# A change to a kernel

A Trainium2 kernel in Tile. Each change is traced through the code before it is run; then its result is given, and at the end why.

## The inputs

From the reference program:

~~~python
D_MODEL = 1024
BATCH = 1
SEQ = 512
DEPTH = 2
DEC_BATCH = 8
DEC_SEQ = 4
PAST_LEN = 2048
PAGE_SIZE = 128
HEAD_DIM = 64
SB_HEADS = 4
SB_WIDTH = SB_HEADS * HEAD_DIM
FOX_HEADS = 4
FOX_WIDTH = FOX_HEADS * HEAD_DIM
SSM_HEADS = 8
SSM_HEAD_DIM = 64
SSM_INNER = SSM_HEADS * SSM_HEAD_DIM
SSM_GROUPS = 2
SSM_STATE = 128
SSM_CONV = 4
SSM_CONV_DIM = SSM_INNER + 2 * SSM_GROUPS * SSM_STATE
SSM_CHUNK = 128
Q_BLOCK = 128
N_BRANCH = 3
FFN_HIDDEN = 4 * D_MODEL
RMS_EPS = 1e-6
NEG_INF = -1e30
DT_MIN = 0.001
DT_MAX = 0.1
SPLIT_SIZES = (SB_WIDTH, SB_WIDTH, SB_WIDTH, FOX_WIDTH, FOX_WIDTH, FOX_WIDTH, FOX_HEADS,
               SSM_INNER, SSM_CONV_DIM, SSM_HEADS, N_BRANCH * D_MODEL)
IN_WIDTH = sum(SPLIT_SIZES)
kernel_name = 'hybrid_stickbreak_ssd_fox_step'
~~~

The reference program's inputs, by name, type and shape:

~~~text
x_prompt: float32 [1, 512, 1024]
x_sample: float32 [8, 4, 1024]
cache_sb_k: float32 [2, 160, 128, 4, 64]
cache_sb_v: float32 [2, 160, 128, 4, 64]
cache_fox_k: float32 [2, 160, 128, 4, 64]
cache_fox_v: float32 [2, 160, 128, 4, 64]
cache_fox_logf: float32 [2, 160, 128, 4]
state_ssm: float32 [2, 8, 8, 64, 128]
state_conv: float32 [2, 8, 3, 1024]
page_table: int32 [8, 16]
norm1_g: float32 [2, 1024]
w_in: float32 [2, 1024, 6156]
b_forget: float32 [2, 4]
conv_w: float32 [2, 4, 1024]
conv_b: float32 [2, 1024]
dt_bias: float32 [2, 8]
a_log: float32 [2, 8]
d_skip: float32 [2, 8]
ssm_norm_g: float32 [2, 512]
w_sb_out: float32 [2, 256, 1024]
w_ssm_out: float32 [2, 512, 1024]
w_fox_out: float32 [2, 256, 1024]
w_o: float32 [2, 1024, 1024]
norm2_g: float32 [2, 1024]
w_up: float32 [2, 1024, 4096]
w_down: float32 [2, 4096, 1024]
final_norm_g: float32 [1024]
~~~

## The kernel

This version passes the check below. Parts that the changes do not touch are left out, as marked.

~~~python
from contextlib import ExitStack
import numpy as np
import concourse.bass as bass
import concourse.tile as tile
from concourse import mybir
F32 = mybir.dt.float32
F32R = mybir.dt.float32r
I32 = mybir.dt.int32
AF = mybir.ActivationFunctionType
OP = mybir.AluOpType
AX = mybir.AxisListType
PSUM = bass.MemoryType.PSUM
DRAM = bass.MemoryType.DRAM
P = 128
D = 1024
KD = D // P
DEPTH = 2
NP = 512
NB = 8
NQ = 4
NS = NB * NQ
T = NP + NS
TH = T // 2
PAST = 2048
PAGE = 128
NPG = PAST // PAGE
HD = 64
HALF = 4 * T
NEG = -1e30
CLAMP = 40.0
EPS = 1e-6
COL_SB = 0
COL_FX = 768
COL_F = 1536
COL_Z = 1540
COL_XBC = 2052
COL_DT = 3076
COL_GATE = 3084
LR = NP + 3 + 7 * NB
LA = LR - 3
FFN = 4096
COUNT = None
def _constants():
    cols, parts, at = {}, [], 0
    def add(name, a):
        nonlocal at
        b = np.zeros((P, a.shape[1]), np.float32)
        b[:a.shape[0]] = a
        cols[name] = (at, at + a.shape[1])
        parts.append(b)
        at += a.shape[1]
# ... lines 52 to 64 left out
    sb = own & (tq[None, :] < q[:, None])
    fx = own & (tq[None, :] <= q[:, None])
# ... lines 67 to 82 left out
    add("rep", np.tile(np.eye(P).reshape(P, 4, 1, 32), (1, 1, 4, 1)).reshape(P, 512))
    return np.ascontiguousarray(np.concatenate(parts, 1)), cols
def _trunk(ctx, tc, i, o, cc):
    nc = tc.nc
    mm, act, dve, pool = nc.tensor.matmul, nc.scalar, nc.vector, nc.gpsimd
    NPOOL = i["cache_sb_k"].shape[1]
    cst = ctx.enter_context(tc.tile_pool(name="cst", bufs=1))
    wp = ctx.enter_context(tc.tile_pool(name="wp", bufs=2))
    hp = ctx.enter_context(tc.tile_pool(name="hp", bufs=12))
    kvp = ctx.enter_context(tc.tile_pool(name="kvp", bufs=4))
    tr = ctx.enter_context(tc.tile_pool(name="tr", bufs=5))
    sm = ctx.enter_context(tc.tile_pool(name="sm", bufs=2))
    ps = ctx.enter_context(tc.tile_pool(name="ps", bufs=1, space=PSUM))
    dr = ctx.enter_context(tc.tile_pool(name="dr", bufs=2, space=DRAM))
    def half(dtype=F32):
        return hp.tile([P, HALF], dtype, tag="half", name="half")
    def blocks(t, n=4):
        return t[:, :n * T].rearrange("p (k t) -> p k t", t=T)
    class Feat:
        def __init__(self, n=KD, dtype=F32):
            self.n = n
            self.tiles = [blocks(half(dtype)) for _ in range(n // 4)]
        def at(self, k, t0, t1):
            return self.tiles[k // 4][:, k % 4, t0:t1]
    class View:
        def __init__(self, ap):
            self.ap, self.n = ap, ap.shape[1]
        def at(self, k, t0, t1):
            return self.ap[:, k, t0:t1]
    def kv():
        return kvp.tile([P, 2048], F32, tag="kv", name="kv")
    def trt():
        return tr.tile([P, 512], F32, tag="tr", name="tr")
    def gt():
        return tr.tile([P, TH], F32, tag="gt", name="gt", bufs=4)
    def rawt():
        return tr.tile([P, LR], F32, tag="raw", name="raw", bufs=2)
    BANKS = {"g": 3, "z": 2, "t": 1, "o": 1, "s": 1}
    def bank(tag):
        return ps.tile([P, 512], F32, tag=tag, name=tag, bufs=BANKS[tag])
    def weave(*streams):
        live = [[0, n, g] for g, n in streams]
        while live:
            s_ = min(live, key=lambda e: e[0] / e[1])
            s_[0] += 1
            try:
                next(s_[2])
            except StopIteration:
                if COUNT is not None:
                    COUNT.append((s_[2].__name__, s_[1], s_[0] - 1))
                live.remove(s_)
    def run(g):
        for _ in g:
            pass
    def chain(*gs):
        for g in gs:
            yield from g
    act.preload_act_table_set("natural_log_exp_and_others")
    C = cst.tile([P, cc["reset"][0]], F32, name="C")
    nc.scalar.dma_start(C, i["consts"][:, :cc["reset"][0]])
    def cv(name, rows=P):
        a, b = cc[name]
        return C[:rows, a:b]
    ident, ones = cv("ident"), cv("ones")
# ... lines 147 to 152 left out
    at = 0
# ... lines 154 to 163 left out
    PC = cst.tile([P, P], F32, name="PC")
# ... lines 165 to 167 left out
    def pc(name, l, k):
        c = pcol[name, l] + k
        return PC[:, c:c + 1]
    DSK = cst.tile([P, DEPTH, 4], F32, name="DSK")
    FB = cst.tile([64, DEPTH, 2], F32, name="FB")
    dve.memset(FB, 0.0)
    with nc.allow_non_contiguous_dma(reason="per-head parameters"):
# ... lines 175 to 182 left out
        ptk = sm.tile([P, 2], I32, name="ptk")
        ptv = sm.tile([P, NB], I32, name="ptv")
        ptl = sm.tile([P, 1], I32, name="ptl")
# ... lines 186 to 193 left out
    epsb = cst.tile([P, 1], F32, name="epsb")
    dve.memset(epsb, EPS)
    sgnb = cst.tile([64, DEPTH], F32, name="sgnb")
    mulc = cst.tile([64, DEPTH], F32, name="mulc")
# ... lines 198 to 202 left out
    for l in range(DEPTH):
        per = []
        for name, src, w, per_page, base in (("k", ptk, 2, 32, "kbase"), ("v", ptv, NB, 32, "vbase"),
                                             ("l", ptl, 1, 1, None)):
            f = sm.tile([P, w], F32, name="idxf" + name)
# ... lines 208 to 211 left out
            n = cst.tile([P, w], I32, name=f"idx{name}{l}")
# ... lines 213 to 217 left out
    lrows = i["cache_fox_logf"].rearrange("l n s h -> (l n) (s h)")
    def gather(dst, rows, index, off):
        nc.gpsimd.indirect_dma_start(dst, None, rows, bass.IndirectOffsetOnAxis(ap=index, axis=0),
                                     element_offset=off)
    def halves():
        return ((0, 0, TH), (1, TH, T))
    def split(hi, lo, src):
        act.copy(hi, src)
        dve.tensor_tensor(lo, src, hi.bitcast(F32), op=OP.subtract)
    def wsplit(raw, kb, n):
        hi = wp.tile([P, kb, n], F32R, tag="wh", name="wh")
        lo = wp.tile([P, kb, n], F32R, tag="wl", name="wl")
        split(hi, lo, raw)
        return hi, lo
    def wslab(src, kb, n):
        raw = wp.tile([P, kb, n], F32, tag="wr", name="wr", bufs=3)
        nc.sync.dma_start(raw, src.rearrange("(k p) c -> p k c", p=P))
        return wsplit(raw, kb, n)
    def unit(w, c0, x, s, tag="g"):
        hi, lo = w
        kb = hi.shape[1]
        t0, t1 = s * TH, (s + 1) * TH
        acc = bank(tag)[:, :TH]
        for k in range(kb):
            wh = hi[:, k, c0:c0 + P]
            mm(acc, wh, x[0].at(k, t0, t1), start=k == 0, stop=False)
            mm(acc, wh, x[1].at(k, t0, t1), start=False, stop=False)
        for k in range(kb):
            mm(acc, lo[:, k, c0:c0 + P], x[0].at(k, t0, t1), start=False, stop=k == kb - 1)
        return acc
    def sigmoid(out, src):
        dve.tensor_scalar(out, src, -CLAMP, None, op0=OP.max)
        act.activation(out, out, AF.Exp, scale=-1.0)
        act.activation(out, out, AF.Ln, bias=1.0)
        dve.scalar_tensor_tensor(out, out, -1.0, src, op0=OP.mult, op1=OP.min)
        act.activation(out, out, AF.Exp)
    def softplus(out, src, hold=None):
        dve.tensor_scalar(out, src, CLAMP, None, op0=OP.min)
        act.activation(out, out, AF.Exp)
        act.activation(out, out, AF.Ln, bias=1.0)
        dve.tensor_tensor(out, out, src, op=OP.max)
    def rstd(rb, ssq, scale, n):
        acc = bank("g")[:, :n]
        mm(acc, ones, ssq)
        act.activation(rb, acc, AF.Ln, scale=scale, bias=epsb)
        act.activation(rb, rb, AF.Exp, scale=-0.5)
    def sumsq(ssq, x, k, s):
        src = x.at(k, s * TH, (s + 1) * TH)
        if k == 0:
            act.activation(ssq, src, AF.Square)
        else:
            q = gt()
            act.activation(q, src, AF.Square)
            dve.tensor_tensor(ssq, ssq, q, op=OP.add)
    def norm(x, gname, l, ssqs):
        h = Feat(dtype=F32R), Feat(dtype=F32R)
        for s, t0, t1 in halves():
            rb = gt()
            rstd(rb, ssqs[s], 1.0 / D, TH)
            for k in range(KD):
                u = gt()
                dve.scalar_tensor_tensor(u, x.at(k, t0, t1), pc(gname, l, k), rb, op0=OP.mult, op1=OP.mult)
                split(h[0].at(k, t0, t1), h[1].at(k, t0, t1), u)
        return h
    def ssq_tiles():
        return [sm.tile([P, TH], F32, tag="ssq", name="ssq") for _ in range(2)]
# ... lines 284 to 296 left out
    for e in range(4):
        z = cst.tile([P, P], F32, name=f"pq{e}")
        dve.memset(z, 0.0)
        pq.append(z)
    def qkv(res, l, col, h, ko, vo):
        t = half()
        q = t[:, :2 * NP].rearrange("p (c t) -> p c t", t=NP)
        kT = t[:, 2 * NP:2 * NP + 2 * T].rearrange("p (c t) -> p c t", t=T)
        vn = tr.tile([P, 5, 256], F32, tag="vn", name="vn", bufs=2)
        qs = sm.tile([P, 2, NS], F32, tag="qs", name="qs")
        res.update(q=q, kT=kT, vn=vn, qs=qs)
        vT = None
        for m in range(6):
            w = wslab(i["w_in"][l][:, col + m * P:col + (m + 1) * P], KD, P)
            c = m % 2
            if m == 4:
                vT = kv()[:, :2 * T].rearrange("p (c t) -> p c t", t=T)
            for s, t0, t1 in halves():
                a = unit(w, 0, h, s)
                if m < 2:
                    act.mul(q[:, c, t0:min(t1, NP)], a[:, :min(t1, NP) - t0], 0.125)
                    if s:
                        act.mul(qs[:, c, :], a[:, NP - t0:], 0.125)
                elif m < 4:
                    act.copy(kT[:, c, t0:t1], a)
                else:
                    act.copy(vT[:, c, t0:t1], a)
                yield
        kn = kv()[:, :1280].rearrange("p (j d) -> p j d", d=256)
        for j in range(5):
            n = P if j < 4 else NS
            b = bank("t")
            for c in range(2):
                nc.tensor.transpose(b[:n, c * P:(c + 1) * P], kT[:, c, j * P:j * P + n], ident)
                nc.tensor.transpose(b[:n, 256 + c * P:256 + (c + 1) * P], vT[:, c, j * P:j * P + n], ident)
            act.copy(kn[:n, j, :], b[:n, :256])
            dve.tensor_copy(vn[:n, j, :], b[:n, 256:])
            if j % 2:
                yield
        for dst, src in ((ko, kn), (vo, vn)):
            nc.sync.dma_start(o["p_" + dst][l, 0].rearrange("(j p) h d -> p j (h d)", p=P), src[:, :4, :])
            nc.sync.dma_start(o["s_" + dst][l].rearrange("b q h d -> (b q) (h d)"), src[:NS, 4, :])
    def diag(ap, q0, fill, strict):
        pool.affine_select(ap, ap, pattern=[[-1, P]], compare_op=OP.is_gt if strict else OP.is_ge,
                           fill=fill, base=0, channel_multiplier=1)
    def sb_weights(w, z, n):
        softplus(w[:, :n], z[:, :n])
        diag(w[:, n - P:n], n - P, 0.0, True)
        dve.tensor_tensor_scan(w[:, n - 1::-1] if n == 512 else w[:, :n][:, ::-1],
                               w[:, :n][:, ::-1], w[:, :n][:, ::-1], 0.0, op0=OP.add, op1=OP.bypass)
        dve.tensor_tensor(w[:, :n], z[:, :n], w[:, :n], op=OP.subtract)
        diag(w[:, n - P:n], n - P, NEG, True)
        act.activation(w[:, :n], w[:, :n], AF.Exp)
    def fx_weights(w, z, n, cq, ck):
        dve.scalar_tensor_tensor(w[:, :n], z[:, :n], cq, ck[:, :n], op0=OP.add, op1=OP.subtract)
        diag(w[:, n - P:n], n - P, NEG, False)
        softmax(w[:, :n])
    def softmax(w):
        st = sm.tile([P, 2], F32, tag="st", name="st", bufs=4)
        dve.tensor_reduce(st[:, 0:1], w, axis=AX.X, op=OP.max, negate=True)
        act.activation(w, w, AF.Exp, bias=st[:, 0:1], accum_out=st[:, 1:2])
        dve.reciprocal(st[:, 1:2], st[:, 1:2])
        dve.tensor_scalar(w, w, st[:, 1:2], None, op0=OP.mult)
    def prompt_attention(r, y, weights):
        for c in range(2):
            for b in range(4):
                n = (b + 1) * P
                wts = []
                for e in range(2):
                    h = 2 * c + e
                    qp = pq[e * 2 + b % 2]
                    hr = slice(64 * e, 64 * e + 64)
                    act.copy(qp[hr], r["q"][hr, c, b * P:(b + 1) * P])
                    z = bank("z")
                    mm(z[:, :n], qp, r["kT"][:, c, :n])
                    w = trt()
                    weights(w, z, n, h, b)
                    yield
                    pt = bank("t")
                    for k in range(b + 1):
                        nc.tensor.transpose(pt[:, k * P:(k + 1) * P], w[:, k * P:(k + 1) * P], ident)
                    wt = trt()
                    act.copy(wt[:, :n], pt[:, :n])
                    wts.append(wt)
                acc = bank("o")[:, :P]
                for k in range(b + 1):
                    for e in range(2):
                        mm(acc[64 * e:64 * e + 64, :], r["vn"][:, k, (2 * c + e) * 64:(2 * c + e) * 64 + 64],
                           wts[e][:, k * P:(k + 1) * P], start=k == 0, stop=k == b)
                act.copy(y[:, c, b * P:(b + 1) * P], acc)
                yield
    def sample_queries(qs):
        Q = sm.tile([P, 640], F32, tag="Q", name="Q", bufs=1)
        Qs = Q[:, :512].rearrange("p (c u r) -> p c u r", c=4, u=4)
        Qn = Q[:, 512:].rearrange("p (c r) -> p c r", c=4)
        pool.memset(Q, 0.0)
        rep = trt()
        nc.sync.dma_start(rep, i["consts"][:, cc["rep"][0]:cc["rep"][1]])
        b = bank("t")
        for c in range(2):
            for u in range(4):
                mm(b[:, (c * 4 + u) * NS:(c * 4 + u + 1) * NS],
                   rep[:, u * P:(u + 1) * P], qs[:, c, :])
        msk = cv("qsel").unsqueeze(1).unsqueeze(2).to_broadcast([P, 2, 4, 4])
        for c in range(2):
            for u in range(4):
                e = u // 2
                dve.tensor_tensor(
                    Qs[:, c::2, u, e * 16:e * 16 + 16].rearrange("p g (q a) -> p g q a", q=4),
                    b[:, (c * 4 + u) * NS:(c * 4 + u + 1) * NS].rearrange("p (g a q) -> p g q a", g=2, q=4),
                    msk, op=OP.mult)
            for e in range(2):
                r = slice(64 * e, 64 * e + 64)
                act.copy(Qn[r, c::2, e * 16:e * 16 + 16].rearrange("p g (q a) -> p g q a", q=4),
                         qs[r, c, :].rearrange("p (g a q) -> p g q a", g=2, q=4))
        return Qs, Qn
    def sample_attention(l, r, kc, vc, y, cums):
        kT, vn = r["kT"], r["vn"]
        W = PAST + NS
        z, s2 = half()[:, :W], half()[:, :W]
        Qs, Qn = sample_queries(r["qs"])
        if cums:
            cums[0](s2)
            cq = cums[1]
        zn = bank("s")
        for c in range(4):
            mm(zn[32 * c:32 * c + 32, :NS], Qn[:, c, :], kT[:, c % 2, NP:])
        def evac(dst, src, ck):
            if cums:
                dve.scalar_tensor_tensor(dst, src, cq, ck, op0=OP.add, op1=OP.subtract)
            else:
                act.copy(dst, src)
# ... lines 429 to 451 left out
        else:
            softplus(s2, z)
            dve.tensor_tensor(s2[:, PAST:], s2[:, PAST:], cv("sb01"), op=OP.mult)
            dve.tensor_tensor_scan(s2[:, ::-1], s2[:, ::-1], s2[:, ::-1], 0.0, op0=OP.add, op1=OP.bypass)
            dve.tensor_tensor(z, z, s2, op=OP.subtract)
            dve.tensor_tensor(z[:, PAST:], z[:, PAST:], cv("sbneg"), op=OP.add)
            act.activation(z, z, AF.Exp)
        yield
        wt = half()[:, :PAST].rearrange("p (t r) -> p t r", r=P)
        zt = z[:, :PAST].rearrange("p (n t) -> p t n", t=16)
        for t4 in range(4):
            b = bank("t")
            for u in range(4):
                nc.tensor.transpose(b[:, u * P:(u + 1) * P], zt[:, t4 * 4 + u, :], ident)
            act.copy(wt[:, t4 * 4:t4 * 4 + 4, :], b.rearrange("p (u r) -> p u r", r=P))
            yield
        b = bank("t")
        nc.tensor.transpose(b[:NS, :P], z[:, PAST:], ident)
        wn = sm.tile([NS, P], F32, tag="wn", name="wn", bufs=1)
        act.copy(wn, b[:NS, :P])
        def rows(ap, a):
            return ap[:, a::4]
        acc = bank("s")
# ... lines 475 to 497 left out
        ys = y[:, :, NP:].rearrange("p c (g n) -> p c g n", g=2)
        for c in range(2):
            for e in range(2):
                hr = slice(64 * e, 64 * e + 64)
                for g in range(2):
                    act.copy(ys[hr, c, g, :].rearrange("p (a q) -> p a q", q=4), bv[hr, g, c, g, 2 * c + e])
        yield
    def small_rows(l, h):
        raw = wp.tile([P, KD, P], F32, tag="wr", name="wr", bufs=3)
        w_in = i["w_in"][l]
        nc.sync.dma_start(raw[:, :, :32], w_in[:, COL_F:COL_F + 32].rearrange("(k p) c -> p k c", p=P))
        nc.sync.dma_start(raw[:, :, 32:], w_in[:, COL_DT:COL_DT + 96].rearrange("(k p) c -> p k c", p=P))
        w = wsplit(raw, KD, P)
        rows = half()[:, :T]
        u = rawt()[:64, :T]
        v = rawt()[:64, :T]
        reset = half()[:64, :T]
        nc.sync.dma_start(reset, i["consts"][:64, cc["reset"][0]:cc["reset"][1]])
        for s, t0, t1 in halves():
            a = unit(w, 0, h, s)
            act.activation(u[:, t0:t1], a[:64], AF.Identity, scale=cv("fsgn", 64), bias=sgnb[:, l:l + 1])
        softplus(v, u)
        dve.tensor_scalar(u, v, mulc[:, l:l + 1], None, op0=OP.mult)
        dve.tensor_tensor_scan(rows[:64], reset, u, 0.0, op0=OP.mult, op1=OP.add)
        dve.tensor_copy(rows[64:96], u[:32])
        dve.tensor_copy(rows[96:128], v[32:64])
        dram = dr.tile([40, T], F32, tag="rowsd", name="rowsd")
        nc.sync.dma_start(dram, rows[:40])
        tok = sm.tile([P, 5, P], F32, tag="tok", name="tok", bufs=1)
        for j in range(5):
            n = P if j < 4 else NS
            b = bank("t")
            nc.tensor.transpose(b[:n, :P], rows[:, j * P:j * P + n], ident)
            dve.tensor_copy(tok[:n, j, :], b[:n, :P])
        with nc.allow_non_contiguous_dma(reason="four values per token"):
            nc.sync.dma_start(o["p_fox_logf"][l, 0].rearrange("(j p) h -> p j h", p=P), tok[:, :4, 64:68])
            nc.sync.dma_start(o["s_fox_logf"][l].rearrange("b q h -> (b q) h"), tok[:NS, 4, 64:68])
        new = sm.tile([4, NS], F32, tag="new", name="new")
        dve.tensor_copy(new, rows[:4, NP:])
        return new, dram, tok
    def cache_cums(l):
        lg = trt()
        gather(lg, lrows, idx[l][2][:, 0:1], 0)
        lv = lg.rearrange("p (s h) -> p h s", h=4)
        cu = trt()
        c3 = cu.rearrange("p (h s) -> p h s", h=4)
        for h in range(4):
            dve.tensor_tensor_scan(c3[:, h, :], lv[:, h, :], lv[:, h, :], 0.0, op0=OP.add, op1=OP.bypass)
        tot = sm.tile([P, 8], F32, tag="tot", name="tot")
        dve.tensor_copy(tot[:, 0:4], c3[:, :, P - 1])
        b = bank("t")
        mm(b[:, 0:4], cv("ltri"), tot[:, 0:4])
        dve.tensor_copy(tot[:, 4:8], b[:, 0:4])
        for h in range(4):
            dve.tensor_scalar(c3[:, h, :], c3[:, h, :], tot[:, 4 + h:5 + h], None, op0=OP.add)
        dram = dr.tile([NB, 4, NPG, P], F32, tag="ckd", name="ckd")
        for bb in range(NB):
            nc.sync.dma_start(dram[bb].rearrange("h g s -> g h s"), c3[bb * NPG:(bb + 1) * NPG])
        bt = bank("t")
        mm(bt[:4, :NB], tot[:, 0:4], cv("bones"))
        tt = sm.tile([4, NB], F32, tag="tt", name="tt")
        dve.tensor_copy(tt, bt[:4, :NB])
        return dram, tt
    def fox_sample_cums(new, ckd, tt):
        cs = sm.tile([32, NS], F32, tag="cs", name="cs", bufs=1)
        dve.memset(cs, 0.0)
        dve.tensor_tensor(cs[:4].rearrange("p (b q) -> p b q", q=4),
                          new.rearrange("p (b q) -> p b q", q=4),
                          tt.unsqueeze(2).to_broadcast([4, NB, 4]), op=OP.add)
        b = bank("t")
        mm(b[:, :NS], cv("selh", 32), cs)
        cn = sm.tile([P, NS + 1], F32, tag="cn", name="cn", bufs=1)
        dve.tensor_copy(cn[:, :NS], b[:, :NS])
        tmp = sm.tile([P, NS], F32, tag="ctmp", name="ctmp", bufs=1)
        dve.tensor_tensor(tmp, cn[:, :NS], cv("pick"), op=OP.mult)
        dve.tensor_reduce(cn[:, NS:], tmp, axis=AX.X, op=OP.add)
        def fill(ck):
            for g in range(2):
                for h in range(4):
                    src = ckd[4 * g:4 * g + 4, h].rearrange("a g s -> a (g s)")
                    nc.sync.dma_start(ck[g * 64 + h * 16:g * 64 + h * 16 + 16, :PAST],
                                      src.unsqueeze(0).to_broadcast([4, 4, PAST]))
            dve.tensor_copy(ck[:, PAST:], cn[:, :NS])
        return fill, cn[:, NS:]
    def conv_state(l):
        st = kv()
        nc.sync.dma_start(st[:24, :D], i["state_conv"][l].rearrange("b i c -> (b i) c"))
        b = bank("t")
        for k in range(KD):
            nc.tensor.transpose(b[:, k * 24:(k + 1) * 24], st[:24, k * P:(k + 1) * P], ident[:24, :24])
        cs = sm.tile([P, KD, 24], F32, tag="convs", name="convs", bufs=1)
        dve.tensor_copy(cs, b[:, :KD * 24].rearrange("p (k n) -> p k n", n=24))
        return cs
    def samp(ap, off):
        return ap[:, off:off + 7 * NB].rearrange("p (b n) -> p b n", n=7)
    def xbc(res, l, h):
        cs = conv_state(l)
        xa = Feat()
        res["xa"] = xa
        co = sm.tile([P, KD, 27], F32, tag="convo", name="convo", bufs=1)
        for m in range(8):
            w = wslab(i["w_in"][l][:, COL_XBC + m * P:COL_XBC + (m + 1) * P], KD, P)
            raw = rawt()
            pool.memset(raw[:, :3], 0.0)
            rs = samp(raw, NP + 3)
            pool.tensor_copy(rs[:, :, :3], cs[:, m, :].rearrange("p (b n) -> p b n", n=3))
            a = unit(w, 0, h, 0)
            act.copy(raw[:, 3:3 + TH], a)
            yield
            a = unit(w, 0, h, 1)
            act.copy(raw[:, 3 + TH:3 + NP], a[:, :NP - TH])
            act.copy(rs[:, :, 3:], a[:, NP - TH:].rearrange("p (b n) -> p b n", n=4))
            dve.tensor_copy(co[:, m, :3], raw[:, NP:NP + 3])
            dve.tensor_copy(co[:, m, 3:].rearrange("p (b n) -> p b n", n=3), rs[:, :, 4:])
            acc = rawt()
            act.activation(acc[:, :LA], raw[:, :LA], AF.Identity, scale=pc("conv_w", l, m), bias=pc("conv_b", l, m))
            for t in range(1, 4):
                dve.scalar_tensor_tensor(acc[:, :LA], raw[:, t:t + LA], pc("conv_w", l, t * 8 + m), acc[:, :LA],
                                         op0=OP.mult, op1=OP.add)
            s = raw
            sigmoid(s[:, :LA], acc[:, :LA])
            dst = xa.tiles[m // 4][:, m % 4]
            dve.tensor_tensor(dst[:, :NP], acc[:, :NP], s[:, :NP], op=OP.mult)
            b1 = NP + 3
            b2 = b1 + 7 * (NB - 1)
            q7 = lambda ap: ap[:, b1:b2].rearrange("p (b n) -> p b n", n=7)[:, :, :4]
            dve.tensor_tensor(dst[:, NP:T - 4].rearrange("p (b n) -> p b n", n=4), q7(acc), q7(s), op=OP.mult)
            dve.tensor_tensor(dst[:, T - 4:], acc[:, b2:b2 + 4], s[:, b2:b2 + 4], op=OP.mult)
            yield
        cn = kv()
        for u in range(2):
            b = bank("t")
            for k in range(4):
                nc.tensor.transpose(b[:27, k * P:(k + 1) * P], co[:, u * 4 + k, :], ident)
            act.copy(cn[:27, u * 512:(u + 1) * 512], b[:27, :])
        nc.sync.dma_start(o["p_conv"][l, 0], cn[:3, :D])
        nc.sync.dma_start(o["s_conv"][l].rearrange("b i c -> (b i) c"), cn[3:27, :D])
    def zgate(res, l, h):
        zs = Feat(4)
        res["zs"] = zs
        for m in range(4):
            w = wslab(i["w_in"][l][:, COL_Z + m * P:COL_Z + (m + 1) * P], KD, P)
            for s, t0, t1 in halves():
                a = unit(w, 0, h, s)
                c, sg = gt(), gt()
                act.copy(c, a)
                sigmoid(sg, c)
                dve.tensor_tensor(zs.at(m, t0, t1), c, sg, op=OP.mult)
                yield
    def ssd(l, xaf, y, tok, dram):
        x0, x1 = xaf.tiles
        kvb = lambda t, n: t.rearrange("p (h l) -> p h l", l=n)
        st = None
        def token_layout(j, n, te):
            b = bank("z")
            for k in range(4):
                nc.tensor.transpose(b[:n, k * P:(k + 1) * P], x0[:, k, j * P:j * P + n], ident)
            xd = trt()
            dtb = tok[:n, j, 96:104].unsqueeze(2).to_broadcast([n, 8, 64])
            dve.tensor_tensor(xd[:n].rearrange("p (h d) -> p h d", d=64), b[:n].rearrange("p (h d) -> p h d", d=64),
                              dtb, op=OP.mult)
            b2 = bank("t")
            for k in range(2):
                nc.tensor.transpose(b2[:n, k * P:(k + 1) * P], x1[:, k, j * P:j * P + n], ident)
            bt = trt()
            act.copy(bt[:n, :256], b2[:n, :256])
            xe = trt()
            pool.tensor_tensor(xe[:n].rearrange("p (h d) -> p h d", d=64), xd[:n].rearrange("p (h d) -> p h d", d=64),
                               te.unsqueeze(2).to_broadcast([n, 8, 64]), op=OP.mult)
            return xd, xe, bt
        for c in range(4):
            t0 = c * P
            A = kv()
            ab = kvb(A[:, :1024], P)
            nc.sync.dma_start(ab, dram[32:40, t0:t0 + P].partition_broadcast(P))
            seg = kvb(A[:, 1024:], P)
            acol = tok[:, c, 32:40].unsqueeze(2).to_broadcast([P, 8, P])
            dve.tensor_tensor(seg, ab, acol, op=OP.subtract)
            te = sm.tile([P, 16], F32, tag="te", name="te")
            dve.tensor_copy(te[:, 0:8], seg[:, :, P - 1])
            act.activation(te[:, 0:8], te[:, 0:8], AF.Exp)
            pool.affine_select(seg, seg, pattern=[[0, 8], [1, P]], compare_op=OP.is_ge, fill=NEG, base=0,
                               channel_multiplier=-1)
            act.activation(seg, seg, AF.Exp)
            act.activation(ab, ab, AF.Exp)
            dve.tensor_copy(te[:, 8:16], ab[:, :, P - 1])
            yield
            xd, xe, bt = token_layout(c, P, te[:, 0:8])
            yield
            b = bank("z")
            for g in range(2):
                mm(b[:, g * P:(g + 1) * P], x1[:, g, t0:t0 + P], x1[:, 2 + g, t0:t0 + P])
            for g in range(2):
                hs = slice(4 * g, 4 * g + 4)
# ... lines 692 to 721 left out
        for k in range(4):
            nc.tensor.transpose(b[:, k * P:(k + 1) * P], st[:, k * P:(k + 1) * P], ident)
        so = trt()
        act.copy(so, b)
        nc.sync.dma_start(o["p_ssm"][l, 0].rearrange("(k e) p n -> (e p) k n", e=2),
                          so.rearrange("p (k n) -> p k n", n=P))
        A = kv()
        ab = kvb(A[:, :256], NS)
        nc.sync.dma_start(ab, dram[32:40, NP:].partition_broadcast(P))
        seg = kvb(A[:NS, 256:512], NS)
        acol = tok[:NS, 4, 32:40].unsqueeze(2).to_broadcast([NS, 8, NS])
        dve.tensor_tensor(seg, ab[:NS], acol, op=OP.subtract)
        te = sm.tile([P, 16], F32, tag="te", name="te")
        pk = kvb(A[:NS, 512:768], NS)
        dve.tensor_tensor(pk, seg, cv("last", NS).unsqueeze(1).to_broadcast([NS, 8, NS]), op=OP.mult)
        dve.tensor_reduce(te[:NS, 0:8], pk, axis=AX.X, op=OP.add)
        act.activation(te[:NS, 0:8], te[:NS, 0:8], AF.Exp)
        dve.tensor_tensor(seg, seg, cv("smneg", NS).unsqueeze(1).to_broadcast([NS, 8, NS]), op=OP.add)
        act.activation(seg, seg, AF.Exp)
        act.activation(ab, ab, AF.Exp)
        dec = kvb(A[:, 768:800], NB)
        for e in range(2):
            r = slice(64 * e, 64 * e + 64)
            dve.tensor_copy(dec[r], ab[r, e::2].rearrange("p k (b q) -> p k b q", q=4)[:, :, :, 3])
        xd, xe, bt = token_layout(4, NS, te[:NS, 0:8])
        b = bank("z")
        for g in range(2):
            mm(b[:NS, g * NS:(g + 1) * NS], x1[:, g, NP:], x1[:, 2 + g, NP:])
        for g in range(2):
            hs = slice(4 * g, 4 * g + 4)
            dve.tensor_tensor(seg[:, hs], seg[:, hs],
                              b[:NS, g * NS:(g + 1) * NS].unsqueeze(1).to_broadcast([NS, 4, NS]), op=OP.mult)
            dve.tensor_tensor(ab[:, hs], ab[:, hs],
                              x1[:, 2 + g, NP:].unsqueeze(1).to_broadcast([P, 4, NS]), op=OP.mult)
        acc = bank("s")
        yd = acc[:, 256:384].rearrange("p (k t) -> p k t", t=NS)
        yo = acc[:, :256].rearrange("p (k e t) -> p k e t", k=4, e=2)
        for k in range(4):
            for e in range(2):
# ... lines 761 to 800 left out
        for k in range(4):
            dve.scalar_tensor_tensor(y[:, k, NP:], x0[:, k, NP:], DSK[:, l, k:k + 1], ts[:, k, :],
                                     op0=OP.mult, op1=OP.add)
        yield
    def ssm_norm(l, y, zs, out):
        for s, t0, t1 in halves():
            for g in range(2):
                ssq = gt()
                for k in (2 * g, 2 * g + 1):
                    dve.tensor_tensor(y[:, k, t0:t1], y[:, k, t0:t1], zs.at(k, t0, t1), op=OP.mult)
                sumsq(ssq, View(y[:, 2 * g:2 * g + 2]), 0, s)
                sumsq(ssq, View(y[:, 2 * g:2 * g + 2]), 1, s)
                rb = gt()
                rstd(rb, ssq, 1.0 / 256, TH)
                for k in (2 * g, 2 * g + 1):
                    u = gt()
                    dve.scalar_tensor_tensor(u, y[:, k, t0:t1], pc("ssm_norm_g", l, k), rb, op0=OP.mult, op1=OP.mult)
                    split(out[0].at(k, t0, t1), out[1].at(k, t0, t1), u)
                yield
    def mix(l, br, wname, y, h, mixed, first, out=None):
        kb = y[0].n
        per = 8 // kb
        wb = None
        todo = []
        def project(m, s, wb, sg):
            t0, t1 = s * TH, (s + 1) * TH
            b = unit(wb, (m % per) * P, y, s)
            if first:
                dve.tensor_tensor(mixed.at(m, t0, t1), sg, b, op=OP.mult)
                return
            dve.tensor_tensor(sg, sg, b, op=OP.mult)
            if out is None:
                dve.tensor_tensor(mixed.at(m, t0, t1), mixed.at(m, t0, t1), sg, op=OP.add)
            else:
                dve.tensor_tensor(sg, mixed.at(m, t0, t1), sg, op=OP.add)
                split(out[0].at(m, t0, t1), out[1].at(m, t0, t1), sg)
        for m in range(KD):
            if m % per == 0:
                wb = wslab(i[wname][l][:, m * P:(m + per) * P], kb, per * P)
            wg = wslab(i["w_in"][l][:, COL_GATE + br * D + m * P:COL_GATE + br * D + (m + 1) * P], KD, P)
            for s in range(2):
                a = unit(wg, 0, h, s)
                c, sg = gt(), gt()
                act.copy(c, a)
                sigmoid(sg, c)
                project(m, s, wb, sg)
                yield
    def branch(y, c0):
        t = half(F32R)[:, :4 * T].rearrange("p (k t) -> p k t", t=T)
        out = View(t[:, 0:2]), View(t[:, 2:4])
        for k in range(2):
            split(out[0].at(k, 0, T), out[1].at(k, 0, T), y[:, c0 + k, :])
        return out
# ... lines 854 to 873 left out
    cums = [cache_cums(l) for l in range(DEPTH)]
    for l in range(DEPTH):
        h = norm(x, "norm1_g", l, ssqs)
        xd = dr.tile([2, P, 4, T], F32, tag="xd", name="xd")
        for u in range(2):
            nc.sync.dma_start(xd[u], x.tiles[u])
        sb, fx, sq = {}, {}, {}
        run(qkv(sb, l, COL_SB, h, "sb_k", "sb_v"))
        new, rowsd, tok = small_rows(l, h)
        y = blocks(half())
        weave((chain(qkv(fx, l, COL_FX, h, "fox_k", "fox_v"), zgate(sq, l, h)), 22),
              (prompt_attention(sb, y[:, 0:2], lambda w, z, n, hd, b: sb_weights(w, z, n)), 24),
              (sample_attention(l, sb, "cache_sb_k", "cache_sb_v", y[:, 0:2], None), 30))
        ckp = half()[:, :2048].rearrange("p (h t) -> p h t", h=4)
        nc.sync.dma_start(ckp, rowsd[:4, :NP].partition_broadcast(P))
        weave((xbc(sq, l, h), 16),
              (prompt_attention(fx, y[:, 2:4],
                                lambda w, z, n, hd, b: fx_weights(w, z, n, tok[:, b, hd:hd + 1], ckp[:, hd, :])), 24),
              (sample_attention(l, fx, "cache_fox_k", "cache_fox_v", y[:, 2:4], fox_sample_cums(new, *cums[l])), 30))
        ym = blocks(half())
        mixed = Feat()
        weave((mix(l, 0, "w_sb_out", branch(y, 0), h, mixed, True), 16),
              (ssd(l, sq["xa"], ym, tok, rowsd), 34))
        ys = Feat(4, F32R), Feat(4, F32R)
        weave((mix(l, 2, "w_fox_out", branch(y, 2), h, mixed, False), 16),
              (ssm_norm(l, ym, sq["zs"], ys), 4))
        m2 = Feat(dtype=F32R), Feat(dtype=F32R)
        run(mix(l, 1, "w_ssm_out", ys, h, mixed, False, out=m2))
        x = Feat()
        for u in range(2):
            nc.sync.dma_start(x.tiles[u], xd[u])
        ssqs = ssq_tiles()
        for m in range(KD):
# ... lines 907 to 914 left out
    for s, t0, t1 in halves():
# ... lines 916 to 932 left out
_INS = ["x_prompt", "x_sample", "cache_sb_k", "cache_sb_v", "cache_fox_k", "cache_fox_v", "cache_fox_logf",
# ... lines 934 to 936 left out
_OUTS = [("y_prompt", (1, NP, D)), ("y_sample", (NB, NQ, D))]
# ... lines 938 to 942 left out
def kernel(**inputs):
# ... lines 944 to 948 left out
    for name in _INS + ["consts"]:
        a = consts if name == "consts" else np.ascontiguousarray(inputs[name])
        arrays[f"in_{name}_dram"] = a
        ins[name] = nc.dram_tensor(f"in_{name}_dram", a.shape, mybir.dt.from_np(a.dtype), kind="ExternalInput").ap()
    for n, (name, shape) in enumerate(_OUTS):
        outs[name] = nc.dram_tensor(f"out_{n}_dram", shape, F32, kind="ExternalOutput").ap()
# ... lines 955 to 960 left out
~~~

## The check

Each version is built for the chip and then run in the instruction-level simulator with its race detector on. The run must end, and the outputs must be finite and agree with the reference within bounds. A version can fail by a data race, a semaphore race, a deadlock, NaN or inf, wrong values, a read of memory that it has not written, or a refusal by the build. The simulator fills memory that was never written with NaN and refuses most reads of bytes that still belong to an earlier tile. Tile gives a tile its slot at its first write; tiles of one tag take their slots in the order in which the code first writes them, while other ready work may be reordered; a deadlock over slots is found when the kernel is built.

## Change 1, to the kernel above

~~~diff
--- before.py
+++ after.py
@@ -305,12 +305,10 @@
         vn = tr.tile([P, 5, 256], F32, tag="vn", name="vn", bufs=2)
         qs = sm.tile([P, 2, NS], F32, tag="qs", name="qs")
         res.update(q=q, kT=kT, vn=vn, qs=qs)
-        vT = None
+        vT = half()[:, :2 * T].rearrange("p (c t) -> p c t", t=T)
         for m in range(6):
             w = wslab(i["w_in"][l][:, col + m * P:col + (m + 1) * P], KD, P)
             c = m % 2
-            if m == 4:
-                vT = kv()[:, :2 * T].rearrange("p (c t) -> p c t", t=T)
             for s, t0, t1 in halves():
                 a = unit(w, 0, h, s)
                 if m < 2:
@@ -322,20 +320,22 @@
                 else:
                     act.copy(vT[:, c, t0:t1], a)
                 yield
-        kn = kv()[:, :1280].rearrange("p (j d) -> p j d", d=256)
         for j in range(5):
             n = P if j < 4 else NS
             b = bank("t")
             for c in range(2):
                 nc.tensor.transpose(b[:n, c * P:(c + 1) * P], kT[:, c, j * P:j * P + n], ident)
                 nc.tensor.transpose(b[:n, 256 + c * P:256 + (c + 1) * P], vT[:, c, j * P:j * P + n], ident)
-            act.copy(kn[:n, j, :], b[:n, :256])
+            kn = gt()
+            act.copy(kn[:n, :256], b[:n, :256])
             dve.tensor_copy(vn[:n, j, :], b[:n, 256:])
+            dst = (o["p_" + ko][l, 0, j * P:(j + 1) * P].rearrange("p h d -> p (h d)") if j < 4 else
+                   o["s_" + ko][l].rearrange("b q h d -> (b q) (h d)"))
+            nc.sync.dma_start(dst, kn[:n, :256])
             if j % 2:
                 yield
-        for dst, src in ((ko, kn), (vo, vn)):
-            nc.sync.dma_start(o["p_" + dst][l, 0].rearrange("(j p) h d -> p j (h d)", p=P), src[:, :4, :])
-            nc.sync.dma_start(o["s_" + dst][l].rearrange("b q h d -> (b q) (h d)"), src[:NS, 4, :])
+        nc.sync.dma_start(o["p_" + vo][l, 0].rearrange("(j p) h d -> p j (h d)", p=P), vn[:, :4, :])
+        nc.sync.dma_start(o["s_" + vo][l].rearrange("b q h d -> (b q) (h d)"), vn[:NS, 4, :])
     def diag(ap, q0, fill, strict):
         pool.affine_select(ap, ap, pattern=[[-1, P]], compare_op=OP.is_gt if strict else OP.is_ge,
                            fill=fill, base=0, channel_multiplier=1)
@@ -410,10 +410,10 @@
                 act.copy(Qn[r, c::2, e * 16:e * 16 + 16].rearrange("p g (q a) -> p g q a", q=4),
                          qs[r, c, :].rearrange("p (g a q) -> p g q a", g=2, q=4))
         return Qs, Qn
-    def sample_attention(l, r, kc, vc, y, cums):
+    def sample_attention(l, r, kc, vc, y, zz, cums):
         kT, vn = r["kT"], r["vn"]
         W = PAST + NS
-        z, s2 = half()[:, :W], half()[:, :W]
+        z, s2 = zz[0][:, :W], zz[1][:, :W]
         Qs, Qn = sample_queries(r["qs"])
         if cums:
             cums[0](s2)
@@ -457,7 +457,7 @@
             dve.tensor_tensor(z[:, PAST:], z[:, PAST:], cv("sbneg"), op=OP.add)
             act.activation(z, z, AF.Exp)
         yield
-        wt = half()[:, :PAST].rearrange("p (t r) -> p t r", r=P)
+        wt = s2[:, :PAST].rearrange("p (t r) -> p t r", r=P)
         zt = z[:, :PAST].rearrange("p (n t) -> p t n", t=16)
         for t4 in range(4):
             b = bank("t")
@@ -502,7 +502,7 @@
                 for g in range(2):
                     act.copy(ys[hr, c, g, :].rearrange("p (a q) -> p a q", q=4), bv[hr, g, c, g, 2 * c + e])
         yield
-    def small_rows(l, h):
+    def small_rows(res, l, h):
         raw = wp.tile([P, KD, P], F32, tag="wr", name="wr", bufs=3)
         w_in = i["w_in"][l]
         nc.sync.dma_start(raw[:, :, :32], w_in[:, COL_F:COL_F + 32].rearrange("(k p) c -> p k c", p=P))
@@ -516,6 +516,7 @@
         for s, t0, t1 in halves():
             a = unit(w, 0, h, s)
             act.activation(u[:, t0:t1], a[:64], AF.Identity, scale=cv("fsgn", 64), bias=sgnb[:, l:l + 1])
+            yield
         softplus(v, u)
         dve.tensor_scalar(u, v, mulc[:, l:l + 1], None, op0=OP.mult)
         dve.tensor_tensor_scan(rows[:64], reset, u, 0.0, op0=OP.mult, op1=OP.add)
@@ -534,7 +535,7 @@
             nc.sync.dma_start(o["s_fox_logf"][l].rearrange("b q h -> (b q) h"), tok[:NS, 4, 64:68])
         new = sm.tile([4, NS], F32, tag="new", name="new")
         dve.tensor_copy(new, rows[:4, NP:])
-        return new, dram, tok
+        res.update(new=new, rowsd=dram, tok=tok)
     def cache_cums(l):
         lg = trt()
         gather(lg, lrows, idx[l][2][:, 0:1], 0)
@@ -633,8 +634,8 @@
         nc.sync.dma_start(o["p_conv"][l, 0], cn[:3, :D])
         nc.sync.dma_start(o["s_conv"][l].rearrange("b i c -> (b i) c"), cn[3:27, :D])
     def zgate(res, l, h):
-        zs = Feat(4)
-        res["zs"] = zs
+        zd = dr.tile([P, 4, T], F32, tag="zd", name="zd")
+        res["zd"] = zd
         for m in range(4):
             w = wslab(i["w_in"][l][:, COL_Z + m * P:COL_Z + (m + 1) * P], KD, P)
             for s, t0, t1 in halves():
@@ -642,35 +643,41 @@
                 c, sg = gt(), gt()
                 act.copy(c, a)
                 sigmoid(sg, c)
-                dve.tensor_tensor(zs.at(m, t0, t1), c, sg, op=OP.mult)
+                dve.tensor_tensor(sg, c, sg, op=OP.mult)
+                nc.sync.dma_start(zd[:, m, t0:t1], sg)
                 yield
-    def ssd(l, xaf, y, tok, dram):
-        x0, x1 = xaf.tiles
-        kvb = lambda t, n: t.rearrange("p (h l) -> p h l", l=n)
+    def heads(t, n):
+        return t.rearrange("p (h l) -> p h l", l=n)
+    def token_layout(xf, tok, j, n, te):
+        x0, x1 = xf.tiles
+        b = bank("z")
+        for k in range(4):
+            nc.tensor.transpose(b[:n, k * P:(k + 1) * P], x0[:, k, j * P:j * P + n], ident)
+        xd = trt()
+        dtb = tok[:n, j, 96:104].unsqueeze(2).to_broadcast([n, 8, 64])
+        dve.tensor_tensor(xd[:n].rearrange("p (h d) -> p h d", d=64), b[:n].rearrange("p (h d) -> p h d", d=64),
+                          dtb, op=OP.mult)
+        b2 = bank("t")
+        for k in range(2):
+            nc.tensor.transpose(b2[:n, k * P:(k + 1) * P], x1[:, k, j * P:j * P + n], ident)
+        bt = trt()
+        act.copy(bt[:n, :256], b2[:n, :256])
+        xe = trt()
+        pool.tensor_tensor(xe[:n].rearrange("p (h d) -> p h d", d=64), xd[:n].rearrange("p (h d) -> p h d", d=64),
+                           te.unsqueeze(2).to_broadcast([n, 8, 64]), op=OP.mult)
+        return xd, xe, bt
+    def ssd_prompt(l, sq):
+        x0, x1 = sq["xa"].tiles
+        tok, dram = sq["tok"], sq["rowsd"]
+        y = blocks(half())
+        sq["y"] = y
         st = None
-        def token_layout(j, n, te):
-            b = bank("z")
-            for k in range(4):
-                nc.tensor.transpose(b[:n, k * P:(k + 1) * P], x0[:, k, j * P:j * P + n], ident)
-            xd = trt()
-            dtb = tok[:n, j, 96:104].unsqueeze(2).to_broadcast([n, 8, 64])
-            dve.tensor_tensor(xd[:n].rearrange("p (h d) -> p h d", d=64), b[:n].rearrange("p (h d) -> p h d", d=64),
-                              dtb, op=OP.mult)
-            b2 = bank("t")
-            for k in range(2):
-                nc.tensor.transpose(b2[:n, k * P:(k + 1) * P], x1[:, k, j * P:j * P + n], ident)
-            bt = trt()
-            act.copy(bt[:n, :256], b2[:n, :256])
-            xe = trt()
-            pool.tensor_tensor(xe[:n].rearrange("p (h d) -> p h d", d=64), xd[:n].rearrange("p (h d) -> p h d", d=64),
-                               te.unsqueeze(2).to_broadcast([n, 8, 64]), op=OP.mult)
-            return xd, xe, bt
         for c in range(4):
             t0 = c * P
             A = kv()
-            ab = kvb(A[:, :1024], P)
+            ab = heads(A[:, :1024], P)
             nc.sync.dma_start(ab, dram[32:40, t0:t0 + P].partition_broadcast(P))
-            seg = kvb(A[:, 1024:], P)
+            seg = heads(A[:, 1024:], P)
             acol = tok[:, c, 32:40].unsqueeze(2).to_broadcast([P, 8, P])
             dve.tensor_tensor(seg, ab, acol, op=OP.subtract)
             te = sm.tile([P, 16], F32, tag="te", name="te")
@@ -682,7 +689,7 @@
             act.activation(ab, ab, AF.Exp)
             dve.tensor_copy(te[:, 8:16], ab[:, :, P - 1])
             yield
-            xd, xe, bt = token_layout(c, P, te[:, 0:8])
+            xd, xe, bt = token_layout(sq["xa"], tok, c, P, te[:, 0:8])
             yield
             b = bank("z")
             for g in range(2):
@@ -725,25 +732,29 @@
         act.copy(so, b)
         nc.sync.dma_start(o["p_ssm"][l, 0].rearrange("(k e) p n -> (e p) k n", e=2),
                           so.rearrange("p (k n) -> p k n", n=P))
+        yield
+    def ssd_sample(l, sq):
+        x0, x1 = sq["xa"].tiles
+        y, tok, dram = sq["y"], sq["tok"], sq["rowsd"]
         A = kv()
-        ab = kvb(A[:, :256], NS)
+        ab = heads(A[:, :256], NS)
         nc.sync.dma_start(ab, dram[32:40, NP:].partition_broadcast(P))
-        seg = kvb(A[:NS, 256:512], NS)
+        seg = heads(A[:NS, 256:512], NS)
         acol = tok[:NS, 4, 32:40].unsqueeze(2).to_broadcast([NS, 8, NS])
         dve.tensor_tensor(seg, ab[:NS], acol, op=OP.subtract)
         te = sm.tile([P, 16], F32, tag="te", name="te")
-        pk = kvb(A[:NS, 512:768], NS)
+        pk = heads(A[:NS, 512:768], NS)
         dve.tensor_tensor(pk, seg, cv("last", NS).unsqueeze(1).to_broadcast([NS, 8, NS]), op=OP.mult)
         dve.tensor_reduce(te[:NS, 0:8], pk, axis=AX.X, op=OP.add)
         act.activation(te[:NS, 0:8], te[:NS, 0:8], AF.Exp)
         dve.tensor_tensor(seg, seg, cv("smneg", NS).unsqueeze(1).to_broadcast([NS, 8, NS]), op=OP.add)
         act.activation(seg, seg, AF.Exp)
         act.activation(ab, ab, AF.Exp)
-        dec = kvb(A[:, 768:800], NB)
+        dec = heads(A[:, 768:800], NB)
         for e in range(2):
             r = slice(64 * e, 64 * e + 64)
             dve.tensor_copy(dec[r], ab[r, e::2].rearrange("p k (b q) -> p k b q", q=4)[:, :, :, 3])
-        xd, xe, bt = token_layout(4, NS, te[:NS, 0:8])
+        xd, xe, bt = token_layout(sq["xa"], tok, 4, NS, te[:NS, 0:8])
         b = bank("z")
         for g in range(2):
             mm(b[:NS, g * NS:(g + 1) * NS], x1[:, g, NP:], x1[:, 2 + g, NP:])
@@ -753,7 +764,7 @@
                               b[:NS, g * NS:(g + 1) * NS].unsqueeze(1).to_broadcast([NS, 4, NS]), op=OP.mult)
             dve.tensor_tensor(ab[:, hs], ab[:, hs],
                               x1[:, 2 + g, NP:].unsqueeze(1).to_broadcast([P, 4, NS]), op=OP.mult)
-        acc = bank("s")
+        acc = bank("o")
         yd = acc[:, 256:384].rearrange("p (k t) -> p k t", t=NS)
         yo = acc[:, :256].rearrange("p (k e t) -> p k e t", k=4, e=2)
         for k in range(4):
@@ -802,7 +813,11 @@
             dve.scalar_tensor_tensor(y[:, k, NP:], x0[:, k, NP:], DSK[:, l, k:k + 1], ts[:, k, :],
                                      op0=OP.mult, op1=OP.add)
         yield
-    def ssm_norm(l, y, zs, out):
+    def ssm_norm(l, sq, out):
+        y = sq["y"]
+        zs = Feat(4)
+        nc.sync.dma_start(zs.tiles[0], sq["zd"])
+        out += [Feat(4, F32R), Feat(4, F32R)]
         for s, t0, t1 in halves():
             for g in range(2):
                 ssq = gt()
@@ -818,6 +833,11 @@
                     split(out[0].at(k, t0, t1), out[1].at(k, t0, t1), u)
                 yield
     def mix(l, br, wname, y, h, mixed, first, out=None):
+        if callable(y):
+            y = y()
+        if first:
+            mixed["m"] = Feat()
+        mixed = mixed["m"]
         kb = y[0].n
         per = 8 // kb
         wb = None
@@ -877,26 +897,29 @@
         xd = dr.tile([2, P, 4, T], F32, tag="xd", name="xd")
         for u in range(2):
             nc.sync.dma_start(xd[u], x.tiles[u])
-        sb, fx, sq = {}, {}, {}
-        run(qkv(sb, l, COL_SB, h, "sb_k", "sb_v"))
-        new, rowsd, tok = small_rows(l, h)
+        sb, fx, sq, mixed = {}, {}, {}, {}
         y = blocks(half())
-        weave((chain(qkv(fx, l, COL_FX, h, "fox_k", "fox_v"), zgate(sq, l, h)), 22),
+        gsb = qkv(sb, l, COL_SB, h, "sb_k", "sb_v")
+        gfx = qkv(fx, l, COL_FX, h, "fox_k", "fox_v")
+        for _ in range(8):
+            next(gsb)
+        zz = half(), half()
+        weave((chain(gsb, small_rows(sq, l, h), gfx, zgate(sq, l, h)), 30),
               (prompt_attention(sb, y[:, 0:2], lambda w, z, n, hd, b: sb_weights(w, z, n)), 24),
-              (sample_attention(l, sb, "cache_sb_k", "cache_sb_v", y[:, 0:2], None), 30))
+              (sample_attention(l, sb, "cache_sb_k", "cache_sb_v", y[:, 0:2], zz, None), 30))
+        tok, rowsd = sq["tok"], sq["rowsd"]
         ckp = half()[:, :2048].rearrange("p (h t) -> p h t", h=4)
         nc.sync.dma_start(ckp, rowsd[:4, :NP].partition_broadcast(P))
-        weave((xbc(sq, l, h), 16),
-              (prompt_attention(fx, y[:, 2:4],
-                                lambda w, z, n, hd, b: fx_weights(w, z, n, tok[:, b, hd:hd + 1], ckp[:, hd, :])), 24),
-              (sample_attention(l, fx, "cache_fox_k", "cache_fox_v", y[:, 2:4], fox_sample_cums(new, *cums[l])), 30))
-        ym = blocks(half())
-        mixed = Feat()
-        weave((mix(l, 0, "w_sb_out", branch(y, 0), h, mixed, True), 16),
-              (ssd(l, sq["xa"], ym, tok, rowsd), 34))
-        ys = Feat(4, F32R), Feat(4, F32R)
-        weave((mix(l, 2, "w_fox_out", branch(y, 2), h, mixed, False), 16),
-              (ssm_norm(l, ym, sq["zs"], ys), 4))
+        zz = half(), half()
+        fxp = prompt_attention(fx, y[:, 2:4],
+                               lambda w, z, n, hd, b: fx_weights(w, z, n, tok[:, b, hd:hd + 1], ckp[:, hd, :]))
+        weave((chain(xbc(sq, l, h), mix(l, 0, "w_sb_out", lambda: branch(y, 0), h, mixed, True)), 32),
+              (chain(fxp, ssd_prompt(l, sq)), 42),
+              (sample_attention(l, fx, "cache_fox_k", "cache_fox_v", y[:, 2:4], zz,
+                                fox_sample_cums(sq["new"], *cums[l])), 30))
+        ys = []
+        weave((mix(l, 2, "w_fox_out", lambda: branch(y, 2), h, mixed, False), 16),
+              (chain(ssd_sample(l, sq), ssm_norm(l, sq, ys)), 22))
         m2 = Feat(dtype=F32R), Feat(dtype=F32R)
         run(mix(l, 1, "w_ssm_out", ys, h, mixed, False, out=m2))
         x = Feat()
~~~

### Trace

1. Hunks in order.
 - `qkv`: `vT` moves from a `kv` tile to a `half` tile. `kn` becomes five `gt` tiles, each stored by its own DMA. `vn` (tag "vn", 2 slots) is unchanged.
 - `sample_attention`: takes `zz`, two `half` tiles, for `z` and `s2`. `wt` becomes a view of `s2`.
 - `small_rows`: becomes a generator with two yields. Results go to `res`.
 - `zgate`: writes `zd` in DRAM through `sg`.
 - `ssd`: split into `ssd_prompt` and `ssd_sample`, with `token_layout` and `heads` lifted out. `acc` moves from bank "s" to bank "o".
 - `ssm_norm`: loads `zs` from `zd` and fills the list `out`.
 - `mix`: takes a callable `y` and keeps `mixed["m"]`.
 - Layer loop: `run(qkv(sb...))` is replaced by eight `next(gsb)` calls. The rest of `gsb` is woven with the attention that consumes it.

2. `kn` in `gt`. A `gt` tile is [P, 272] and the access is `kn[:n, :256]`, which fits. `act.copy(kn[:n, :256], b[:n, :256])` comes before the DMA, with n = 32 at j = 4. The destination `o["p_" + ko][l, 0, j * P:(j + 1) * P]` covers 4 × 128 = 512 rows, and j = 4 goes to the `s_` output with 32 rows. Closed.

3. `wt` over `s2`: does a live reader lose `s2`? In the stick-breaking arm the last printed reader is `dve.tensor_tensor(z, z, s2, op=OP.subtract)`, traced before the copies into `wt`. Tile orders that write after that read. The fox arm is partly left out. Width 2048 fits inside 2080. Closed for the printed arm.

4. Does every attention operand exist when it is traced? In `qkv` each of m = 0..5 yields twice. The eight `next(gsb)` calls run m = 0..3, both halves, and stop at the yield of m = 3, s = 1. By then `q`, `qs` and `kT` are written in full. `res.update` ran on the first call, so `sb["vn"]` names a tile, but no byte of it is written. The writer is `dve.tensor_copy(vn[:n, j, :], b[:n, 256:])` in the j loop.

5. The rest of `gsb`, as chain steps:
 - Step 1: m = 4, s = 0. Step 2: m = 4, s = 1.
 - Step 3: m = 5, s = 0. Step 4: m = 5, s = 1.
 - Step 5: j = 0 and 1, yielding at `if j % 2`. Step 6: j = 2 and 3.
 - Step 7: j = 4, the `vn` stores, then `small_rows` up to its first yield.

 The total is 6 + 2 + 14 + 8 = 30, which equals the 30 given to `weave`. So `vn[:, 0, :]` is first written at chain step 5.

6. `prompt_attention` for c = 0, b = 0:
 - Step 1 does e = 0 through `weights(...)` and yields.
 - Step 2 transposes e = 0, does `weights` for e = 1 and yields.
 - Step 3 transposes e = 1 and runs `mm(acc[64 * e:64 * e + 64, :], r["vn"][:, k, (2 * c + e) * 64:(2 * c + e) * 64 + 64], ...)` with k = 0.

 So step 3 reads `vn[:, 0, 0:64]` and `vn[:, 0, 64:128]`. Three steps per block over eight blocks make 24, as given.

7. Is chain step 5 traced before attention step 3? `weave` picks `min(live, key=lambda e: e[0] / e[1])`, with ties by list order and lengths 30, 24, 30.
 - At 0, 0, 0: chain 1, attention 1, sample 1.
 - At .033, .042, .033: chain 2, sample 2.
 - At .067, .042, .067: attention 2.
 - At .067, .083, .067: chain 3, sample 3.
 - At .100, .083, .100: attention 3.

 Attention step 3 therefore runs with the chain at step 3, in the middle of the `vT` projection. Chain step 5 comes later. The matmul that reads `vn[:, 0, :]` is traced before any write of that tile.

8. Could Tile repair the order? It derives dependencies from the access history as the code is traced, so a read with no earlier write gets no producer. The later `tensor_copy` becomes a write after that read, which holds it behind the matmul. Reordering of ready work cannot put it in front. In layer 0, `vn` of `sb` is the first tile of its tag, so no earlier data stands behind it either. The read meets memory never written. It is fixed by the Python order and holds on every schedule.

9. Do later blocks suffer too? After attention 3 (.125) come chain 4 and sample 4 (.133), then attention 4 at .125. Chain step 5 follows. Attention step 6 reads k = 0 and 1, and its turn comes at ratio 5/24 = .208. By then the chain has passed step 6 (.2), so `vn` blocks 0 to 3 exist. The hole is the first block only: prompt positions 0..127 of heads 0 and 1.

10. Does a slot deadlock at build come before it? The `half` tag has 12 slots. In the first weave, `h` holds 4, `sb` `t` 1, `vT` 1, `zz` 2, `y` 1, and `rows` and `reset` 2, making 11. `x` leaves after the `xd` stores and `norm`. When the `fx` tiles arrive, `sb`'s `vT`, `rows` and `reset` have their last readers already traced. Closed for this weave.

11. In the second weave, `h` 4, `y` 1, `fx` `t` 1, `ckp` 1, `zz` 2, `xa` 2 and one branch make 12. `mixed` needs a thirteenth slot at chain step 17, so it waits for `ckp`, `fx` `t` or `zz`. Can those readers proceed? `fxp` uses `tr`, `st` and banks "z", "t", "o", while the stalled `mix` holds `gt` and bank "g". `fxp` needs neither, so it can finish and free `ckp`. No cycle shows.

12. `ssd_prompt` reads `sq["xa"]` after `fxp`'s 24 steps, at ratio 24/42 = .571. The chain is then past step 16 of 32, where `xbc` has written all eight blocks. `branch(y, 0)` is called at chain step 17 and reads `y[:, 0:2]`, finished in the first weave. `ys` is filled by `out +=` in place before the last `mix` reads it. Closed.

13. `zd`: each `nc.sync.dma_start(zd[:, m, t0:t1], sg)` is traced in the first weave, and `nc.sync.dma_start(zs.tiles[0], sq["zd"])` in the third. The Trainium skill's DMA page says that one queue does not order a DMA reading what an earlier one wrote; a completion wait does. Tile tracks the DRAM tile and emits that wait. Eight writes cover 4 × 544 columns. Closed.

14. Bank "o" for `ssd_sample`: after the second weave its earlier users are complete in trace order, and the third weave has no attention stream. `yd` and `yo` stay within 384 of 512 columns. Closed.

15. Weighing. The one certain fault is the matmul in attention step 3, which reads `vn` two chain steps before its first copy. No slot cycle was found to come earlier at build. NaN in the outputs could be another face of the same read, but the read itself comes first. The forecast is a read of unwritten memory.

Verdict before the run: it reads memory that it has not written, or goes out of bounds (chance of passing: 4 in 100).

### Result

The version read memory that it had not written, or went out of bounds.

~~~text
RuntimeError: Attempt to read data for sbuf tensor vn_443 (id: 86) accessed memory that's uninitialized
~~~

## Trying a fix

Steps 4 to 7 found this fault: the `vn_443` of the message is the tile of `vn` there, "uninitialized" because its first copy is traced two chain steps late. The repair must put chain step 5 before attention step 3; two more `next(gsb)` calls do it.

~~~diff
--- before.py
+++ after.py
@@ -902,8 +902,8 @@
         gsb = qkv(sb, l, COL_SB, h, "sb_k", "sb_v")
         gfx = qkv(fx, l, COL_FX, h, "fox_k", "fox_v")
-        for _ in range(8):
+        for _ in range(10):
             next(gsb)
         zz = half(), half()
-        weave((chain(gsb, small_rows(sq, l, h), gfx, zgate(sq, l, h)), 30),
+        weave((chain(gsb, small_rows(sq, l, h), gfx, zgate(sq, l, h)), 28),
               (prompt_attention(sb, y[:, 0:2], lambda w, z, n, hd, b: sb_weights(w, z, n)), 24),
               (sample_attention(l, sb, "cache_sb_k", "cache_sb_v", y[:, 0:2], zz, None), 30))
~~~

With 10 calls ahead and lengths 28, 24, 30, the chain takes its third step at 2/28 = .071, before attention takes its third at 2/24 = .083, so `vn` blocks 0 and 1 are written first. Blocks 2 and 3 follow at 3/28, ahead of attention step 9. Slot demand hardly moves. The risk left is a fault in later weaves, such as a slot cycle around `mixed`, or one resting on left-out lines. Chance of passing: 80 in 100.

The patched version passed the check.

The run confirms that two more `next(gsb)` calls put the first `vn` copy ahead of its reader; the patched version was not run on a chip. The patch cures the fault. It gives up the weaving of both halves of m = 4 with attention; m = 5 and the j loop stay woven. The order rests on the ratios 2/28 and 2/24. Exhausting `gsb` before `prompt_attention` starts would remove that reliance. The two changed lines were not tested apart.

## Why change 1 failed

The rule, from the message, is that a matmul's read of its SBUF operand needs an earlier write. The order in which the code is traced decides which comes first, and Tile keeps a copy traced after the matmul behind it. In the passing kernel `run(qkv(sb, l, COL_SB, h, "sb_k", "sb_v"))` finished every copy into the `vn` of `sb` before any attention step.

A chip would be harmed (not run): the matmul would take whatever bytes lie there instead of the V rows.

The trace in hindsight. No step was needed beyond 4 to 7: step 7 decided the case, and steps 4, 5 and 6 hold when recounted. Step 3 closed only the printed arm of `sample_attention`; the fox arm is partly left out. Step 11's tally stops before the `y` tile of `ssd_prompt` and the second tile of `mixed`, so its slot argument is incomplete. The patched version leaves the second weave, `wt` over `s2`, `zd` and bank "o" alone and passes, which settles those doubts for the simulator.

To carry over. When a producer generator that ran to its end is interleaved with its consumer, walk the scheduler's ratios step by step and check that every part of a tile is written, in traced order, before it is read; a name stored early in a dictionary is no write.
